# A change to a kernel

A Trainium2 kernel in raw Bass. Each change is traced through the code before it is run; then its result is given, and at the end why.

## The inputs

From the reference program:

~~~python
D_MODEL = 1024
BATCH = 1
SEQ = 256
DEPTH = 2
N_META = 16
N_EVEN = (DEPTH + 1) // 2
N_ODD = DEPTH // 2
EPS = 1e-5
D_SSD = D_MODEL // 2
SSD_HEADDIM = 64
SSD_HEADS = D_SSD // SSD_HEADDIM
SSD_GROUPS = 2
SSD_STATE = 128
SSD_CONV = 5
SSD_CHUNK = 128
SSD_CONV_DIM = D_SSD + 2 * SSD_GROUPS * SSD_STATE
D_DIFF = D_MODEL // 2
DIFF_HEADDIM = 64
DIFF_HEADS = D_DIFF // (2 * DIFF_HEADDIM)
ROPE_THETA = 500000.0
ROPE_DIM = DIFF_HEADDIM // 4
Q_BLOCK = 128
IN_AB = D_SSD + SSD_CONV_DIM + 2 * SSD_HEADS + 3 * D_DIFF
D_HYENA = D_MODEL
HYENA_SHORT = 3
HYENA_BANDS = 16
HYENA_EMB = 2 * HYENA_BANDS + 1
HYENA_FILTER_WIDTH = 64
HYENA_SHIFT = 0.05
HYENA_TARGET = 1e-2
HYENA_FAST_DECAY = 0.3
HYENA_SLOW_DECAY = 1.5
D_FF = 2816
N_EXPERTS = 8
TOP_K = 2
D_FF_EXPERT = 3584
kernel_name = 'hybrid_ssd_diffattn_hyena_moe_encoder'
F32 = jnp.float32
~~~

The reference program's inputs, by name, type and shape:

~~~text
x: float32 [1, 256, 1024]
meta_tokens: float32 [16, 1024]
norm_mix_even: float32 [1, 1024]
w_in_ab: float32 [1, 1024, 3088]
ssd_conv_w: float32 [1, 5, 1024]
ssd_conv_b: float32 [1, 1024]
ssd_a_log: float32 [1, 2, 8]
ssd_dt_bias: float32 [1, 2, 8]
ssd_d: float32 [1, 2, 8]
ssd_norm_w: float32 [1, 512]
diff_lambda: float32 [1, 4, 64]
diff_subln_w: float32 [1, 128]
w_out_ab: float32 [1, 1024, 1024]
norm_ffn_even: float32 [1, 1024]
ffn_w_gate: float32 [1, 1024, 2816]
ffn_w_up: float32 [1, 1024, 2816]
ffn_w_down: float32 [1, 2816, 1024]
norm_mix_odd: float32 [1, 1024]
hy_w_in: float32 [1, 1024, 3072]
hy_b_in: float32 [1, 3072]
hy_conv_w: float32 [1, 3, 3072]
hy_conv_b: float32 [1, 3072]
hy_f_w1: float32 [1, 33, 64]
hy_f_b1: float32 [1, 64]
hy_f_w2: float32 [1, 64, 64]
hy_f_b2: float32 [1, 64]
hy_f_w3: float32 [1, 64, 64]
hy_f_b3: float32 [1, 64]
hy_f_w4: float32 [1, 64, 2048]
hy_f_freq: float32 [1, 3, 64]
hy_skip: float32 [1, 1024]
hy_w_out: float32 [1, 1024, 1024]
hy_b_out: float32 [1, 1024]
norm_ffn_odd: float32 [1, 1024]
moe_router: float32 [1, 1024, 8]
moe_w_gate: float32 [1, 8, 1024, 3584]
moe_w_up: float32 [1, 8, 1024, 3584]
moe_w_down: float32 [1, 8, 3584, 1024]
final_norm: float32 [1024]
~~~

## The kernel

This version passes the check below. Parts that the changes do not touch are left out, as marked.

~~~python
from contextlib import ExitStack
import math
import numpy as np
import concourse.bass as bass
from concourse import mybir
F32 = mybir.dt.float32
F32R = mybir.dt.float32r
BF16 = mybir.dt.bfloat16
I32 = mybir.dt.int32
ALU = mybir.AluOpType
ACT = mybir.ActivationFunctionType
AX = mybir.AxisListType
P = 128
D = 1024
KT = D // P
SEQ = 256
META = 16
T = SEQ + META
TOKS = [(0, P), (P, P), (2 * P, T - 2 * P)]
# ... lines 20 to 29 left out
HY = 3 * D
SHORT = 3
RING = 4
SLOT = 11 * 256
CAP = 128
WIDE = 512
# ... lines 36 to 42 left out
C_NME, C_CW, C_CB, C_SNW, C_SUB, C_NFE, C_NMO, C_BIN, C_SKIP, C_BOUT, C_A = 0, 8, 48, 56, 60, 61, 69, 77, 101, 109, 117
C_HCW, C_HCB, C_NFO, C_FIN, C_B = 128, 200, 224, 232, 240
C_FV = 256
K_SIZES = [("ident", P), ("perm", P), ("cos", T), ("sin", T), ("uf", 3 * T), ("ub", 3 * T), ("cf", 3 * HALF), ("sf", 3 * HALF),
           ("ck", 2 * HALF), ("sk", 2 * HALF), ("ci", 2 * SEQ), ("si", 2 * SEQ), ("wc", KT * 2 * META), ("us", 2 * SEQ), ("iota", CAP), ("tri", NE * NE),
           ("nth", LATER * NE), ("expert", LATER * NE)]
K_AT = {}
_at = 0
for _name, _n in K_SIZES:
# ... lines 52 to 58 stand in the diff
    def put(name, a):
        at, n = K_AT[name]
        c[:a.shape[0], at:at + n] = a.reshape(a.shape[0], n)
    def tiles(a):
        out = np.zeros((3, P) + a.shape[1:], f32)
        out.reshape((3 * P,) + a.shape[1:])[:a.shape[0]] = a
        return out.transpose(1, 0, 2)
    put("ident", np.eye(P, dtype=f32))
    perm = np.zeros((P, P), f32)
    cos = np.ones((P, T), f32)
# ... lines 69 to 72 left out
    for base in (0, 64):
        for i in range(8):
            perm[base + 8 + i, base + i] = -1.0
            perm[base + i, base + 8 + i] = 1.0
            cos[base + i] = cos[base + 8 + i] = np.cos(ang[:, i])
            sin[base + i] = sin[base + 8 + i] = np.sin(ang[:, i])
    put("perm", perm)
# ... lines 80 to 82 left out
    put("uf", tiles((j <= i).astype(f32)))
# ... lines 84 to 107 left out
    deltas = np.abs(np.linspace(lo, hi, D, dtype=f32))
# ... lines 109 to 113 left out
class Steps:
    def __init__(self, eng, chain):
        self.eng, self.chain, self.count, self.i, self.per = eng, chain, {}, None, {}
    def __call__(self, ins, sem=None):
        sem = self.chain if sem is None else sem
        ins.then_inc(sem, 1)
        n = self.count[id(sem)] = self.count.get(id(sem), 0) + 1
        self.eng.wait_ge(sem, n if self.i is None or id(sem) not in self.per else self.per[id(sem)] * self.i + n)
# ... lines 122 to 126 left out
    def end(self, times):
        for s, k in self.per.items():
            assert self.count.get(s, 0) - self.start.get(s, 0) == k, (self.count.get(s, 0), self.start.get(s, 0), k)
            self.count[s] = self.start.get(s, 0) + k * times
        self.i = None
def tile_order():
    order = []
# ... lines 134 to 142 stand in the diff
    add("xs", 0, 3)
    add("cb", 0, 6)
    for s in range(10):
        if s < 8:
            add("row", 2 * s, 2)
        if s < 6:
            add("proj", 12 + 2 * s, 2)
# ... lines 150 to 188 left out
NUMBER = {key: n for n, key in enumerate(ORDER)}
CREDIT = {"hy": 8, "gate": 4, "up": 4}
def trunk(nc, A, out):
    ctx = ExitStack()
    with ctx:
        sems = {}
        def sem(name):
            if name not in sems:
                sems[name] = ctx.enter_context(nc.semaphore(name))
            return sems[name]
# ... lines 199 to 201 left out
        hT = sb("hT", [P, KT, T])
        xn = sb("xn", [P, KT, T])
        sq = sb("sq", [P, KT, T])
        rstd = sb("rstd", [P, T])
# ... lines 206 to 208 left out
        prow = sb("prow", [P, 3, P])
        par = sb("par", [P, 264])
        ones = sb("ones", [P, P])
        eps = sb("eps", [P, 1])
# ... lines 213 to 218 left out
        crd = sb("crd", [P, 16])
# ... lines 220 to 223 left out
        with ExitStack() as early:
            arena = early.enter_context(nc.sbuf_tensor("arena", [P, arena_n], F32))
            ring = early.enter_context(nc.sbuf_tensor("ring", [P, RING, SLOT], F32))
# ... lines 227 to 231 left out
        ring_hi, ring_lo = overlay("ring_hi", 13600, 2, SLOT), overlay("ring_lo", arena_n, RING, SLOT)
# ... lines 233 to 243 left out
        xtk_hi = sb("xtk_hi", [P, 2, D], F32R)
        xtk_lo = sb("xtk_lo", [P, 2, D], F32R)
        ye_hi = sb("ye_hi", [P, D], F32R)
        ye_lo = sb("ye_lo", [P, D], F32R)
# ... lines 248 to 254 left out
        xtk = sq[:].rearrange("p k t -> p (k t)")[:, 0:2 * D].rearrange("p (t d) -> p t d", t=2)
        osb2 = raw[:, 0, :].rearrange("p (t d) -> p t d", t=2)
        def const(name, *dims):
            at, n = K_AT[name]
            a = ktab[:, at:at + n]
            return a.rearrange("p (a b) -> p a b", a=dims[0]) if dims else a
        ident, perm, cosT, sinT = const("ident"), const("perm"), const("cos"), const("sin")
        UF, UB, CF, SF = (const(n, 3) for n in ("uf", "ub", "cf", "sf"))
        CK, SK, CI, SI, US, WC = const("ck", 2), const("sk", 2), const("ci", 2), const("si", 2), const("us", 2), const("wc", KT)
# ... lines 264 to 266 left out
        def area(at, a, b=None, c=None):
            n = a * (b or 1) * (c or 1)
            assert at + n <= arena_n, (at, n)
            v = arena[:, at:at + n]
            if c:
                return v.rearrange("p (a b c) -> p a b c", a=a, b=b)
            return v.rearrange("p (a b) -> p a b", a=a) if b else v
# ... lines 274 to 285 left out
        cat = area(20064, 8, T)
        ysb = area(22240, 4, T)
        dtw = area(23328, 8, 48)
        csr = area(23712, 2, T)
        convt = area(24256, 2, T)
# ... lines 291 to 296 stand in the diff
        osb = area(16256, 4, T)
        stat = area(17344, 24, 4)
        sg = area(11968, 4, T)
        ffp = area(13056, 2, T)
        KR = area(0, 2, D)
        KI = area(2048, 2, D)
        kfb = area(6144, 3, 2 * D)
        KE = area(12288, 2, D)
        KO = area(14336, 2, D)
        win = area(19232, 3, D)
        fw4 = xn[:].rearrange("p k t -> p (k t)")[:, 0:2 * D]
# ... lines 308 to 314 left out
        vtok = area(14864, 3, D)
        YR = area(17936, 2, D)
        YI = area(19984, 2, D)
# ... lines 318 to 320 left out
        def ready(eng, group, k):
            n = NUMBER[(group, k)]
            eng.wait_ge(sem("tile_ready"), n + 1)
            return ps[n % 8]
        def used(group):
            return sem("used_" + group)
        block = ctx.enter_context(nc.Block())
        w_in = A["w_in_ab"][0].rearrange("(k p) n -> p k n", p=P)
        stream = []
        for c in [512 + 256 * b for b in range(4)] + [0, 256] + [1552 + 256 * b for b in range(6)]:
            stream.append((w_in[:, :, c:c + 256], KT))
        w_out = A["w_out_ab"][0].rearrange("(k p) n -> p k n", p=P)
        for b in range(4):
            stream.append((w_out[:, :, 256 * b:256 * b + 256], KT))
        wg0 = A["ffn_w_gate"][0].rearrange("(k p) n -> p k n", p=P)
        wu0 = A["ffn_w_up"][0].rearrange("(k p) n -> p k n", p=P)
        for b in range(FFT // 2):
            stream.append((wg0[:, :, 256 * b:256 * b + 256], KT))
            stream.append((wu0[:, :, 256 * b:256 * b + 256], KT))
        wd0 = A["ffn_w_down"][0].rearrange("(k p) n -> p k n", p=P)
        for b in range(4):
            for half in range(2):
                stream.append((wd0[:, 11 * half:11 * half + 11, 256 * b:256 * b + 256], 11))
        hwi = A["hy_w_in"][0].rearrange("(k p) n -> p k n", p=P)
        for c in [D + 256 * b for b in range(8)] + [256 * b for b in range(4)]:
            stream.append((hwi[:, :, c:c + 256], KT))
        hwo = A["hy_w_out"][0].rearrange("(k p) n -> p k n", p=P)
        for b in range(4):
            stream.append((hwo[:, :, 256 * b:256 * b + 256], KT))
        B_WO, B_FF, B_DN, B_HY, B_HO = 12, 16, 38, 46, 58
        def last_tile(n):
            if n < B_WO:
                return ("proj", 2 * n + 1)
# ... lines 354 to 359 left out
                return ("down", (n - B_DN) // 2 * 2 + (n - B_DN) % 2)
            return ("hy", 2 * (n - B_HY) + 1) if n < B_HO else ("ho", 2 * (n - B_HO) + 1)
        slot_in = [sem(f"slot{i}_in") for i in range(RING)]
        def slot(n, k=KT):
            return ring[:, n % RING, 0:k * 256].rearrange("p (k n) -> p k n", k=k)
# ... lines 365 to 372 stand in the diff
                    (0, C_NFE, A["norm_ffn_even"].rearrange("e (t p) -> (e t) p", p=P)),
                    (0, C_NMO, A["norm_mix_odd"].rearrange("e (t p) -> (e t) p", p=P)),
                    (0, C_BIN, A["hy_b_in"][:, D:].rearrange("e (t p) -> (e t) p", p=P)),
                    (0, C_BIN + 16, A["hy_b_in"][:, 0:D].rearrange("e (t p) -> (e t) p", p=P)),
                    (0, C_SKIP, A["hy_skip"].rearrange("e (t p) -> (e t) p", p=P)),
                    (0, C_BOUT, A["hy_b_out"].rearrange("e (t p) -> (e t) p", p=P)),
                    (1, C_HCB - P, A["hy_conv_b"][:, D:].rearrange("e (t p) -> (e t) p", p=P)),
                    (1, C_HCB - P + 16, A["hy_conv_b"][:, 0:D].rearrange("e (t p) -> (e t) p", p=P)),
                    (1, C_NFO - P, A["norm_ffn_odd"].rearrange("e (t p) -> (e t) p", p=P)),
                    (1, C_FIN - P, A["final_norm"].rearrange("(t p) -> t p", p=P))]
            for k in range(SHORT):
                rows.append((1, 24 * k, A["hy_conv_w"][0, k:k + 1, D:].rearrange("e (t p) -> (e t) p", p=P)))
                rows.append((1, 24 * k + 16, A["hy_conv_w"][0, k:k + 1, 0:D].rearrange("e (t p) -> (e t) p", p=P)))
            for which, at, src in rows:
                sp.dma_start(prow[at:at + src.shape[0], which, :], src).then_inc(sem("param_in"), 16)
# ... lines 388 to 397 stand in the diff
                    sp.dma_start(win, A["k_window"]).then_inc(sem("window_in"), 16)
                    sp.wait_ge(sem("xn2_ready"), KT)
                    sp.dma_start(fw4[0:64, :], A["hy_f_w4"][0]).then_inc(sem("window_in"), 16)
                sp.dma_start(slot(n, k), src).then_inc(slot_in[n % RING], 16)
            sp.wait_ge(sem("hyena_done"), 1)
            def load_gu(j, S, e, s, wait):
                if wait:
                    sp.wait_ge(sem("gu_used"), 4 * S + (j - 3))
                src = moe[("moe_w_gate", "moe_w_up")[j // 2]][0, bass.ds(e, 1), WIDE * (j % 2):WIDE * (j % 2) + WIDE, WIDE * s:WIDE * s + WIDE]
                dst = raw[:, j, :].rearrange("p (k n) -> p k n", k=4)
                sp.dma_start(dst, src.rearrange("e (k p) n -> p (e k) n", p=P)).then_inc(sem(f"unit_in{j}"), 16)
            def load_d(j, S, e, s, wait):
                if wait:
                    sp.wait_ge(sem("d_used"), 2 * S + (j - 1))
                src = moe["moe_w_down"][0, bass.ds(e, 1), WIDE * s + 256 * j:WIDE * s + 256 * j + 256, :]
                dst = raw[:, 4 + j, :].rearrange("p (k n) -> p k n", k=2)
                sp.dma_start(dst, src.rearrange("e (k p) n -> p (e k) n", p=P)).then_inc(sem(f"unit_in{4 + j}"), 16)
# ... lines 415 to 430 left out
            with sp.Fori(1, NE) as i:
                item(i, i, i - 1)
            sp.wait_ge(sem("later_table"), 1)
            more = sp.value_load(tab[0:1, 0:1], min_val=0, max_val=LATER)
            with sp.If(more > 0):
                with sp.Fori(0, more) as j:
                    before = sp.value_load(tab[0:1, bass.ds(j + 1, 1)], min_val=0, max_val=NE - 1)
                    e = sp.value_load(tab[0:1, bass.ds(j + 2, 1)], min_val=0, max_val=NE - 1)
                    item(j + NE, e, before)
            last = sp.value_load(tab[0:1, bass.ds(more + 1, 1)], min_val=0, max_val=NE - 1)
            for j in range(2):
                load_d(j, STAGES * more + (STAGES * NE - 1), last, STAGES - 1, True)
            for half, name in enumerate(("out_ready_dve", "out_ready_act")):
                for tt in range(2):
                    sp.wait_ge(sem(name), tt + 1)
                    c = slice(512 * half, 512 * half + 512)
                    sp.dma_start(out[0, tt * P:(tt + 1) * P, c], osb2[:, tt, c]).then_inc(sem("out_done"), 16)
            sp.wait_ge(sem("out_done"), 64)
        @block.gpsimd
        def _(pool):
            g = Steps(pool, sem("pool_chain"))
# ... lines 452 to 457 stand in the diff
                if h >= 2:
                    pool.wait_ge(sem("m_ready"), h - 1)
                for tt, (t0, n) in enumerate(TOKS):
                    g(nc.gpsimd.tensor_scalar(W1[0:n, h % 2, tt, :], UB[0:n, tt, :], dtw[0:n, 4, 16 * tt + 8 + h:16 * tt + 9 + h],
                                              None, ALU.mult), sem("w1_ready"))
            for j in range(4, 8):
                pool.wait_ge(used("proj"), 12 + j + 1)
                g(nc.gpsimd.tensor_tensor(cat[:, j, :], qk[:, j, :], cosT, ALU.mult), sem("k_by_cos"))
            for lt in range(2):
                pool.wait_ge(sem("kt_scaled"), lt + 1)
                g(nc.gpsimd.tensor_tensor(KO[:, lt, :], kfb[:, lt, 0:D], kfb[:, lt, D:2 * D], ALU.subtract), sem("ko_ready"))
# ... lines 469 to 483 left out
                pool.wait_ge(used("xk"), k + 1)
                at = (slice(None), k % 2, slice(512 * (k // 2), 512 * (k // 2) + 512))
                g(nc.gpsimd.tensor_tensor(xtk_lo[at], xtk[at], xtk_hi[at].bitcast(F32), ALU.subtract), sem("xtk_ready"))
        @block.scalar
# ... lines 488 to 495 stand in the diff
            def sqrt_table():
                a(nc.scalar.activation(crd[:, 9:10], eps[:, 0:1], ACT.Sqrt))
            def root(group, k, n, cols=T, part=slice(0, P), sig="rms_ready"):
                t = ready(act, group, k)
# ... lines 500 to 520 stand in the diff
            act.dma_start(lam_in, A["diff_lambda"].rearrange("e a h -> e (a h)").partition_broadcast(P)).then_inc(sem("dt_in"), 16)
            act.dma_start(d_in, A["ssd_d"].rearrange("e a h -> e (a h)").partition_broadcast(P)).then_inc(sem("dt_in"), 16)
            act.dma_start(ktab[:, K_FIRST:], A["k_table"][:, K_FIRST:]).then_inc(sem("table_in"), 16)
            act.dma_start(sel8[:], A["k_sel8"]).then_inc(sem("table_in"), 16)
            act.dma_start(zpos[:], A["k_zpos"]).then_inc(sem("filter_in"), 16)
# ... lines 526 to 533 left out
            for j in range(8):
                if j == 4:
                    act.wait_ge(sem("dt_raw"), 1)
                    act.wait_ge(sem("dt_in"), 16 * 5)
                    a(nc.scalar.activation(dtw[:, 7, 0:16], a_log, ACT.Exp))
# ... lines 539 to 544 stand in the diff
            for j in range(4):
                t = ready(act, "proj", 8 + j)
                a(nc.scalar.activation(zs[:, j, :], t[:, 0:T], ACT.Silu), used("proj"))
            for k in range(2):
                copy("cs", k, csr[0:HEADS, k, :], HEADS)
            t = ready(act, "cs", 2)
            a(nc.scalar.activation(dtw[:, 6, 0:32], t[:, 0:32], ACT.Copy))
            a(nc.scalar.activation(dtw[0:META, 6, 32:48], t[0:META, 32:48], ACT.Copy), used("cs"))
            for tt, (t0, n) in enumerate(TOKS):
# ... lines 554 to 557 left out
            def decay_rows(h):
                for way, dst in ((0, M[:, h % 4]), (1, RB[:, h % 2])):
                    if way == 1 and h >= 2:
                        act.wait_ge(sem("decay_sum"), h - 1)
                    t = ready(act, "row", 2 * h + way)
                    for tt, (t0, n) in enumerate(TOKS):
                        a(nc.scalar.activation(dst[0:n, tt, :], t[0:n, 0:T], ACT.Relu, scale=-1.0,
                                               bias=dtw[0:n, 6, 16 * tt + 8 * way + h:16 * tt + 8 * way + h + 1]),
                          used("row") if tt == 2 else None)
            def decay_exp(h):
                act.wait_ge(sem("decay_sum"), h + 1)
                a(nc.scalar.activation(M[:, h % 4, 0:2, :], M[:, h % 4, 0:2, :], ACT.Exp, scale=-1.0))
                a(nc.scalar.activation(M[0:META, h % 4, 2, :], M[0:META, h % 4, 2, :], ACT.Exp, scale=-1.0), sem("decay_ready"))
            for s in range(9):
# ... lines 572 to 575 left out
                if s < 6:
                    for j in range(12 + 2 * s, 14 + 2 * s):
                        if j < 16:
                            copy("proj", j, qk[:, j - 12, :], scale=64.0 ** -0.5)
                        elif j < 20:
                            copy("proj", j, qk[:, j - 12, :])
                        else:
                            copy("proj", j, vf[:, j - 20, :])
# ... lines 584 to 586 left out
            a(nc.scalar.activation(sq[:, 0:4, :], ysb, ACT.Square), sem("act_squares"))
            for k in range(2):
                t = ready(act, "gss", k)
                a(nc.scalar.activation(sq[:, 4 + k, :], t[:, 0:T], ACT.Sqrt, bias=eps[:, 0:1], scale=1.0 / 256), used("gss"))
            for tt, (t0, n) in enumerate(TOKS):
# ... lines 592 to 594 left out
            def exps(h):
                for tt, (t0, n) in enumerate(TOKS):
                    for m in range(2):
                        k = 6 * h + 2 * tt + m
                        act.wait_ge(sem("max_ready"), k + 1)
                        t = ready(act, "score", k)
                        if 3 * h + tt >= 2 and m == 0:
                            act.wait_ge(sem("a_ready"), 3 * h + tt - 1)
                        a(nc.scalar.activation(pr[0:n, (3 * h + tt) % 2, m, :], t[0:n, 0:T], ACT.Exp,
                                               bias=stat[0:n, k, 0:1], accum_out=stat[0:n, k, 1:2]), used("score"))
            exps(0)
            for h in range(ATT):
                if h + 1 < ATT:
                    exps(h + 1)
                for kt, (k0, n) in enumerate(TOKS):
                    copy("at", 3 * h + kt, aT[0:n, h % 2, kt, :], n)
            act.wait_ge(used("o"), ATT)
            a(nc.scalar.activation(sq[:, 0:4, :], osb, ACT.Square), sem("act_squares"))
            sqrt_table()
            for k in range(4):
                t = ready(act, "oss", k)
                a(nc.scalar.activation(sq[:, 4 + k, :], t[:, 0:T], ACT.Sqrt, bias=eps[:, 0:1], scale=1.0 / P), used("oss"))
# ... lines 617 to 619 left out
            def squares(group, s, k, toks=slice(0, T)):
                act.wait_ge(used(group), k + 1)
                a(nc.scalar.activation(sq[:, k, toks], hT[:, k, toks], ACT.Square), sem(s))
            def ring_high(n, i=0, k=KT):
                act.wait_ge(slot_in[n % RING], 16 * (n // RING + 1) + 16 * i)
                nc.scalar.activation((ring_hi if n < B_HY else ring_hi2)[:, n % 2, 0:256 * k], ring[:, n % RING, 0:256 * k], ACT.Copy).then_inc(sem("ring_high"), 1)
# ... lines 626 to 635 left out
            def norm_high(first):
                for k in range(KT):
                    act.wait_ge(sem("xn_plain"), first + k + 1)
                    nc.scalar.activation(xn_hi[:, k, :], xn[:, k, :], ACT.Copy).then_inc(sem("xn_high"), 1)
# ... lines 640 to 691 left out
            def first_tap(i, b):
# ... lines 693 to 701 left out
                a(nc.scalar.activation(o, pad[:, b, 0:T], ACT.Identity, bias=column(C_HCB), scale=column(C_HCW)), sem("tap0_ready"))
# ... lines 703 to 717 left out
            def high_gu(j, S):
                act.wait_ge(sem(f"unit_in{j}"), 16 * S + 16)
                nc.scalar.activation(w_hi[:, j, :], raw[:, j, :], ACT.Copy).then_inc(sem("gu_high"), 1)
            def high_d(j, S):
                act.wait_ge(sem(f"unit_in{4 + j}"), 16 * S + 16)
                nc.scalar.activation(w_hi[:, 4 + j, :], raw[:, 4 + j, :], ACT.Copy).then_inc(sem("d_high"), 1)
# ... lines 724 to 741 left out
            def turned_high(S):
                act.wait_ge(sem("turned"), S + 1)
                nc.scalar.activation(eh_hi[:].rearrange("p a b -> p (a b)"), ps[2][:, :], ACT.Copy).then_inc(sem("eh_high"), 1)
            def gathered_high(i):
                for half in range(2):
                    act.wait_ge(sem("gather_ready"), 2 * i + half + 1)
                    nc.scalar.activation(xg_hi[:, 4 * half:4 * half + 4, :].rearrange("p a b -> p (a b)"), ps[6 + half][:, :],
                                         ACT.Copy).then_inc(sem("xg_high"), 1)
            def result_high(n):
                act.wait_ge(sem("d_used"), 2 * STAGES * n)
                for half in range(2):
                    c = slice(512 * half, 512 * half + 512)
                    nc.scalar.activation(ye_hi[:, c], ps[4 + half][:, :], ACT.Identity, scale=gslot[:, 0:1]).then_inc(sem("ye_high"), 1)
            def scatter_table(i):
                act.wait_ge(sem("sel_turned"), i + 1)
                nc.scalar.activation(SELT[:], ps[3][:, 0:SEQ], ACT.Copy).then_inc(sem("selt_ready"), 1)
                nc.scalar.activation(gslot[:], ps[3][:, SEQ:SEQ + 1], ACT.Copy).then_inc(sem("gslot_ready"), 1)
# ... lines 759 to 795 left out
            for c in range(4):
                act.wait_ge(sem("comb_used"), 4 * more + (4 * NE - 3 + c))
                k = slice(2 * c, 2 * c + 2)
                nc.scalar.activation(sq[:, k, 0:SEQ], hT[:, k, META:T], ACT.Square).then_inc(sem("final_squares"), 1)
            for tt in range(2):
                act.wait_ge(sem("final_ss"), tt + 1)
                nc.scalar.activation(rstd[:, tt:tt + 1], ps[tt][:, 0:1], ACT.Sqrt, bias=eps[:, 0:1], scale=1.0 / D).then_inc(sem("final_root"), 1)
            act.wait_ge(sem("final_rstd"), 1)
            for tt in range(2):
                act.wait_ge(sem("final_turn"), 3 + tt)
                nc.scalar.activation(osb2[:, tt, 512:1024], ps[4 + tt][:, :], ACT.Identity, scale=rstd[:, tt:tt + 1]).then_inc(sem("out_ready_act"), 1)
        @block.vector
        def _(dve):
            v = Steps(dve, sem("dve_chain"))
            V = nc.vector
            def mult_add(out_, in0, scalar, in1, s=None, op0=ALU.mult, op1=ALU.add):
                v(V.scalar_tensor_tensor(out=out_, in0=in0, scalar=scalar, in1=in1, op0=op0, op1=op1), s)
            def norm(group, col, toks=slice(0, T), s=None, weights=par):
                n = toks.stop - toks.start
                dve.wait_ge(used(group), 1)
                v(V.reciprocal(rstd[:, 0:n], rstd[:, 0:n]))
                for k in range(KT):
                    mult_add(xn[:, k, 0:n], hT[:, k, toks], par[:, col + k:col + k + 1], rstd[:, 0:n], s, ALU.mult, ALU.mult)
            def square(lo, hi, s, toks=slice(0, T)):
                v(V.tensor_tensor(sq[:, lo:hi, toks], hT[:, lo:hi, toks], hT[:, lo:hi, toks], ALU.mult), s)
            v(V.memset(xp, 0.0), sem("xp_zero"))
# ... lines 822 to 831 stand in the diff
            v(V.tensor_reduce(lam[:, 0:1], lam_in[:, 0:64], AX.X, ALU.add))
            v(V.tensor_reduce(lam[:, 1:2], lam_in[:, 128:192], AX.X, ALU.add), sem("lam_sums"))
            for odd in range(2):
                r = slice(64 * odd, 64 * odd + 64)
                d2 = d_in[r, :].rearrange("p (w t o) -> p w t o", w=2, o=2)
                v(V.tensor_tensor(dskip[r, :], d2[:, 0, :, odd], d2[:, 1, :, odd], ALU.add))
            for j in range(8):
                if j == 4:
                    t = ready(dve, "dt", 0)
# ... lines 841 to 843 left out
                    mult_add(dtw[:, 1, :], dtw[:, 0, :], -1.0, dtw[:, 0, :], sem("dt_raw"), ALU.mult, ALU.max)
                    dve.wait_ge(sem("dt_log"), 1)
                    mult_add(dtw[:, 4, :], dtw[:, 0, :], 0.0, dtw[:, 3, :], sem("dt_ready"), ALU.max, ALU.add)
                    for tt in range(3):
                        mult_add(dtw[:, 5, 16 * tt:16 * tt + 16], dtw[:, 4, 16 * tt:16 * tt + 16], -1.0, dtw[:, 7, 0:16], sem("a_vec_ready"), ALU.mult, ALU.mult)
                dve.wait_ge(used("proj"), j + 1)
                w = lambda k: par[:, C_CW + 8 * k + j:C_CW + 8 * k + j + 1]
# ... lines 851 to 853 left out
                v(V.tensor_scalar(c, xp[:, j, 0:T], w(0), par[:, C_CB + j:C_CB + j + 1], ALU.mult, ALU.add))
                for k in range(1, CONV):
                    mult_add(c, xp[:, j, k:k + T], w(k), c, sem("conv_ready") if k == CONV - 1 else None)
            def ssd_out(pair):
                t = ready(dve, "y", pair)
                mult_add(ysb[:, pair, :], xbc[:, pair, :], dskip[:, pair:pair + 1], t[:, 0:T], used("y"))
                v(V.tensor_tensor(ysb[:, pair, :], ysb[:, pair, :], zs[:, pair, :], ALU.mult), sem("yz_ready"))
            dve.wait_ge(sem("table_in"), 32)
            for h in range(HEADS):
                m, wt = M[:, h % 4], W[:, h % 2]
                for tt, (t0, n) in enumerate(TOKS):
                    dve.wait_ge(sem("w1_ready"), 3 * h + tt + 1)
                    mult_add(wt[0:n, tt, :], UF[0:n, tt, :], dtw[0:n, 4, 16 * tt + h:16 * tt + h + 1], W1[0:n, h % 2, tt, :])
# ... lines 867 to 881 left out
            for j in range(8):
                t = ready(dve, "rope", j)
# ... lines 884 to 891 left out
            def ssd_norm(g):
                dve.wait_ge(used("gss"), g + 1)
                v(V.reciprocal(sq[:, 4 + g, :], sq[:, 4 + g, :]))
                for k in range(2 * g, 2 * g + 2):
                    mult_add(cat[:, k, :], ysb[:, k, :], par[:, C_SNW + k:C_SNW + k + 1], sq[:, 4 + g, :], sem("cat_ready"), ALU.mult, ALU.mult)
# ... lines 897 to 899 left out
            def row_max(k):
                n = TOKS[(k % 6) // 2][1]
                t = ready(dve, "score", k)
                v(V.tensor_reduce(stat[0:n, k, 0:1], t[0:n, 0:T], AX.X, ALU.max, negate=True), sem("max_ready"))
            def combine(h, tt):
# ... lines 905 to 907 left out
                v(V.reciprocal(stat[0:n, k:k + 2, 2:3], stat[0:n, k:k + 2, 1:2]))
# ... lines 909 to 911 left out
                mult_add(at_[0:n, h % 2, tt, :], pk[:, 1, :], stat[0:n, k + 1, 3:4], pk[:, 0, :], sem("a_ready"))
# ... lines 913 to 930 left out
            for k in range(4):
                dve.wait_ge(used("oss"), k + 1)
                v(V.reciprocal(sq[:, 4 + k, :], sq[:, 4 + k, :]))
                mult_add(cat[:, 4 + k, :], osb[:, k, :], lam[:, 5:6], sq[:, 4 + k, :], sem("cat_ready"), ALU.mult, ALU.mult)
# ... lines 935 to 943 left out
            def ring_low(n, i=0, k=KT):
# ... lines 945 to 947 left out
                V.tensor_tensor(ring_lo[:, n % RING, c], ring[:, n % RING, c], high.bitcast(F32), ALU.subtract).then_inc(sem("ring_split"), 1)
# ... lines 949 to 951 left out
            def split_norm(col, s, first):
                for k in range(KT + 1):
# ... lines 954 to 956 left out
                    if k >= 1:
                        dve.wait_ge(sem("xn_high"), first + k)
                        V.tensor_tensor(xn_lo[:, k - 1, :], xn[:, k - 1, :], xn_hi[:, k - 1, :].bitcast(F32), ALU.subtract).then_inc(sem(s), 1)
# ... lines 960 to 967 left out
            V.memset(crd[:, 2:3], 0.0).then_inc(used("gate"), CREDIT["gate"])
# ... lines 969 to 1004 left out
            for lt, (t0, n) in enumerate(TOKS):
# ... lines 1006 to 1010 left out
                V.memset(crd[:, 6:7], 0.0).then_inc(sem("kt_scaled"), 1)
                if lt < 2:
                    v(V.tensor_tensor(KE[:, lt, :], kfb[:, lt, 0:D], kfb[:, lt, D:2 * D], ALU.add), sem("ke_ready"))
# ... lines 1014 to 1022 left out
            for i, (pp, ts) in enumerate(((P, slice(0, 2)), (META, slice(2, 3)))):
                dve.wait_ge(sem("kabs_ready"), i + 1)
                v(V.tensor_tensor(kfb[0:pp, ts, 0:D], kfb[0:pp, ts, 0:D], kfb[0:pp, ts, D:2 * D], ALU.add), sem("kabs_sum"))
# ... lines 1026 to 1031 left out
            V.memset(crd[:, 4:5], 0.0).then_inc(used("hy"), CREDIT["hy"])
            v.credit(sem("taps_ready"), 8)
            def taps(i, b):
# ... lines 1035 to 1042 left out
                mult_add(o, pad[:, b, 2:2 + T], w2, o, sem("taps_ready"))
# ... lines 1044 to 1068 left out
            for j in range(8):
# ... lines 1070 to 1075 left out
                v(V.tensor_tensor(xn[:, j, 0:SEQ], ytmp[:, 1, :], hyc[:, 16 + j, META:T], ALU.mult), sem("yh_ready"))
            v(V.memset(crd[:, 5:6], 0.0), sem("hyena_done"))
# ... lines 1078 to 1088 left out
            norm("ss4", C_NFO, slice(META, T), sem("xn4_ready"))
# ... lines 1090 to 1220 left out
            for c in range(4):
                add_result(more + NE, c)
                dve.wait_ge(sem("comb_used"), 4 * more + (4 * NE - 3 + c))
                for k in (2 * c, 2 * c + 1):
                    V.tensor_scalar(xn[:, k, 0:SEQ], hT[:, k, META:T], par[:, C_FIN + k:C_FIN + k + 1], None, ALU.mult).then_inc(sem("final_xn"), 1)
            dve.wait_ge(sem("final_root"), 2)
            V.reciprocal(rstd[:, 0:2], rstd[:, 0:2]).then_inc(sem("final_rstd"), 1)
            dve.wait_ge(sem("final_rstd"), 1)
            for tt in range(2):
                dve.wait_ge(sem("final_turn"), tt + 1)
                V.tensor_scalar(osb2[:, tt, 0:512], ps[2 + tt][:, :], rstd[:, tt:tt + 1], None, ALU.mult).then_inc(sem("out_ready_dve"), 1)
        @block.tensor
        def _(pe):
            def open_tile(group, k):
                n = NUMBER[(group, k)]
                if n >= 8:
                    g, j = ORDER[n - 8]
                    if g == "vspec":
                        pe.wait_ge(sem("prod_ready"), 2 * j + 2)
                    else:
                        pe.wait_ge(used(g), j + 1 + CREDIT.get(g, 0))
                return ps[n % 8]
            def close(ins):
                ins.then_inc(sem("tile_ready"), 1)
            def mm(o, l, r, start=True, stop=True):
                return nc.tensor.matmul(o, l, r, start=start, stop=stop)
            def product(o, hi, lo, moving, start, stop):
                mm(o, hi, moving[0], start, False)
                mm(o, hi, moving[1], False, False)
                return mm(o, lo, moving[0], False, stop)
            def split_block(n, k=KT):
                return [a.rearrange("p (k n) -> p k n", k=k) for a in ((ring_hi if n < B_HY else ring_hi2)[:, n % 2, 0:256 * k], ring_lo[:, n % RING, 0:256 * k])]
            def turn(o, src, n=P):
                return nc.tensor.transpose(o, src, ident[0:n, 0:n])
            def arrived(n):
                pe.wait_ge(slot_in[n % RING], 16 * (n // RING + 1))
            def linear(group, j0, n, rhs, cols=T, coming=None):
                arrived(n)
                w = slot(n)
                for j in range(2):
                    o = open_tile(group, j0 + j)
                    for k in range(KT):
                        if coming is not None and j == 0:
                            pe.wait_ge(coming, k + 1)
                        last = mm(o[:, 0:cols], w[:, k, 128 * j:128 * j + 128], rhs[:, k, 0:cols], k == 0, k == KT - 1)
                    close(last)
            def sum_squares(group, k, lo, hi, cols=slice(0, T)):
                o = open_tile(group, k)
                for q in range(lo, hi):
                    last = mm(o[:, 0:cols.stop - cols.start], ones[:], sq[:, q, cols], q == lo, q == hi - 1)
                close(last)
            def add_squares(group, s, k0, n, toks=slice(0, T)):
                o = open_tile(group, 0) if k0 == 0 else ps[NUMBER[(group, 0)] % 8]
                for k in range(k0, k0 + n):
                    pe.wait_ge(sem(s), k + 1)
                    last = mm(o[:, 0:toks.stop - toks.start], ones[:], sq[:, k, toks], k == 0, k == KT - 1)
# ... lines 1277 to 1305 stand in the diff
                    for tt, (t0, m) in enumerate(TOKS):
                        for k in range(KT):
                            last = mm(o[0:m, 16 * tt:16 * tt + 16], xn[:, k, t0:t0 + m], wdt[:, k, :], k == 0, k == KT - 1)
                    close(last)
            pe.wait_ge(sem("a_vec_ready"), 3)
            pe.wait_ge(sem("table_in"), 32)
            for way, U in enumerate((UF, UB)):
                o = open_tile("cs", way)
                for tt, (t0, n) in enumerate(TOKS):
                    last = mm(o[0:HEADS, 0:T], dtw[0:n, 5, 16 * tt + 8 * way:16 * tt + 8 * way + 8], U[0:n, tt, :], tt == 0, tt == 2)
                close(last)
            o = open_tile("cs", 2)
            for tt, (t0, n) in enumerate(TOKS):
                for way, U in enumerate((UF, UB)):
                    for st, (s0, m) in enumerate(TOKS):
                        last = mm(o[0:n, 16 * tt + 8 * way:16 * tt + 8 * way + 8], U[0:m, st, t0:t0 + n],
                                  dtw[0:m, 5, 16 * st + 8 * way:16 * st + 8 * way + 8], st == 0, st == 2)
            close(last)
            pe.wait_ge(sem("xbc_ready"), 8)
            for tt, (t0, n) in enumerate(TOKS):
                o = open_tile("xs", tt)
                for c in range(4):
                    last = turn(o[0:n, P * c:P * c + P], xbc[:, c, t0:t0 + n])
                close(last)
            for g in range(2):
                for tt, (t0, n) in enumerate(TOKS):
                    o = open_tile("cb", 3 * g + tt)
                    close(mm(o[0:n, 0:T], xbc[:, 4 + g, t0:t0 + n], xbc[:, 6 + g, :]))
            pe.wait_ge(used("cs"), 3)
            pe.wait_ge(used("xs"), 3)
            for s in range(10):
                if s < 8:
                    for way in range(2):
                        o = open_tile("row", 2 * s + way)
                        close(mm(o[:, 0:T], sel8[:, P * s:P * s + P], csr[0:HEADS, way, :]))
                if s < 6:
                    linear("proj", 12 + 2 * s, 6 + s, xn)
                if s >= 3 and s % 2 == 1:
                    pair = (s - 3) // 2
                    o = open_tile("y", pair)
                    for h in (2 * pair, 2 * pair + 1):
                        pe.wait_ge(sem("m_ready"), h + 1)
                        r = 64 * (h % 2)
                        for tt, (t0, n) in enumerate(TOKS):
                            last = mm(o[r:r + 64, 0:T], xT[0:n, tt, 64 * h:64 * h + 64], M[0:n, h % 4, tt, :], tt == 0, tt == 2)
                    close(last)
            pe.wait_ge(used("proj"), 24)
# ... lines 1353 to 1359 stand in the diff
                o = open_tile("vt", tt)
                for c in range(4):
                    last = turn(o[0:n, P * c:P * c + P], vf[:, c, t0:t0 + n])
                close(last)
            pe.wait_ge(sem("qk_ready"), 8)
            pe.wait_ge(used("vt"), 3)
            def scores(h):
                for tt, (t0, n) in enumerate(TOKS):
                    for m in range(2):
                        o = open_tile("score", 6 * h + 2 * tt + m)
                        r = slice(64 * m, 64 * m + 64)
                        close(mm(o[0:n, 0:T], qk[r, h, t0:t0 + n], qk[r, 4 + h, :]))
            scores(0)
            for h in range(ATT):
# ... lines 1374 to 1376 left out
                for kt, (k0, m) in enumerate(TOKS):
                    o = open_tile("at", 3 * h + kt)
                    for tt, (t0, n) in enumerate(TOKS):
                        last = turn(o[0:m, t0:t0 + n], at_[0:n, h % 2, tt, k0:k0 + m], n)
                    close(last)
                o = open_tile("o", h)
                pe.wait_ge(used("at"), 3 * h + 3)
# ... lines 1384 to 1390 stand in the diff
                o = open_tile("mlp", k)
                if k:
                    pe.wait_ge(sem("sin_ready"), k)
                close(mm(o[0:64, 0:ZT], fw23[:, k - 1, :] if k else fw1[:], harg[0:64, 3, :] if k else zpos[:]))
            pe.wait_ge(sem("filter_in"), 64)
            pe.wait_ge(sem("cat_ready"), 4)
            filter_layer(0)
            for part in range(2):
                for j in range(4):
                    n = B_WO + j // 2
                    if part == 0:
                        if j % 2 == 0:
                            arrived(n)
                        open_tile("wo", j)
                    o = ps[NUMBER[("wo", j)] % 8]
                    for k in range(4 * part, 4 * part + 4):
                        if j == 0:
                            pe.wait_ge(sem("cat_ready"), k + 1)
                        last = mm(o[:, 0:T], slot(n)[:, k, P * (j % 2):P * (j % 2) + P], cat[:, k, :], k == 0, k == KT - 1)
                    if part:
                        close(last)
# ... lines 1412 to 1421 left out
            def swiglu_columns(i, c):
                for part in range(2):
# ... lines 1424 to 1426 left out
                    for j in range(2):
# ... lines 1428 to 1434 left out
                        close(last)
# ... lines 1436 to 1440 left out
            for b in range(4):
                for half in range(2):
# ... lines 1443 to 1445 left out
                    if half == 0:
                        o2 = [open_tile("down", 2 * b + j) for j in range(2)]
                    for j in range(2):
# ... lines 1449 to 1454 left out
                        if half:
                            close(last)
# ... lines 1457 to 1463 left out
            for k in range(12):
                t0, n = TOKS[k // 4]
                o = open_tile("kt", k)
                close(mm(o[0:n, :], harg[0:64, 3, t0:t0 + n], fw4[0:64, 512 * (k % 4):512 * (k % 4) + 512]))
# ... lines 1468 to 1473 left out
            for k in range(8):
                pe.wait_ge(sem("ke_ready" if k % 4 < 2 else "ko_ready"), 2)
                f = slice(P * (k // 4), P * (k // 4) + P)
                table, src = (CK, KE) if k % 4 < 2 else (SK, KO)
# ... lines 1478 to 1505 left out
            for k in range(6):
                t0, n = TOKS[k // 2]
# ... lines 1508 to 1525 left out
            for b in range(4):
                linear("ho", 2 * b, B_HO + b, xn, SEQ, coming=sem("yh_ready") if b == 0 else None)
# ... lines 1528 to 1684 left out
~~~

## The check

Each version is built for the chip and then run in the instruction-level simulator with its race detector on. The run must end, and the outputs must be finite and agree with the reference within bounds. A version can fail by a data race, a semaphore race, a deadlock, NaN or inf, wrong values, a read of memory that it has not written, or a refusal by the build. The simulator fills memory that was never written with NaN and refuses most reads of bytes that still belong to an earlier tile. The race detector takes semaphore waits and drains, with what follows from them, as order. Queue order serves between TensorE's matmuls and transposes, except in the row-tile case below; on another engine it does not order a compute instruction's write after an earlier compute instruction's read, whatever the distance. It also counts as data races, when nothing orders them, two engines on one PSUM bank and 32-partition quadrant, reads included; two matmuls from different row tiles of one tiling mode into one bank and quadrant; and two Pool instructions in which different Q7 cores both read or both write the same 16 partitions, the cores being counted from each operand's start partition. A wait on an engine's compute instruction covers its earlier compute instructions. Most reads of SBUF or PSUM bytes last written under another tensor's name are refused, padding included.

## Change 1, to the kernel above

~~~diff
--- before.py
+++ after.py
@@ -52,7 +52,7 @@
     K_AT[_name] = (_at, _n)
     _at += _n
 K_ALL = _at
-K_FIRST = K_AT["uf"][0]
+K_FIRST = K_AT["perm"][0]
 def shape_constants():
     f32 = np.float32
     c = np.zeros((P, K_ALL), f32)
@@ -134,9 +134,11 @@
     def add(group, first, n=1):
         order.extend((group, k) for k in range(first, first + n))
     add("xin", 0, 5)
+    add("nme", 0)
+    add("ss1", 0)
+    add("proj", 0, 2)
     add("param", 0)
-    add("ss1", 0)
-    add("proj", 0, 4)
+    add("proj", 2, 2)
     add("dt", 0)
     add("proj", 4, 8)
     add("cs", 0, 3)
@@ -291,6 +293,7 @@
         ropet = area(24256, 2, T)
         xtok = area(11904, 2, D)
         mtok = area(13952, D)
+        xsum = area(17344, 4)
         pr = area(11904, 2, 2, T)
         at_ = area(12992, 2, 3, T)
         aT = area(14624, 2, 3, T)
@@ -365,8 +368,12 @@
         moe = {n: A[n] for n in ("moe_w_gate", "moe_w_up", "moe_w_down")}
         @block.sync
         def _(sp):
-            rows = [(0, C_NME, A["norm_mix_even"].rearrange("e (t p) -> (e t) p", p=P)),
-                    (0, C_CW, A["ssd_conv_w"].rearrange("e k (t p) -> (e k t) p", p=P)),
+            for tt in range(2):
+                sp.dma_start(xtok[:, tt, :], A["x"][0, tt * P:(tt + 1) * P, :]).then_inc(sem(f"x{tt}_in"), 16)
+            sp.dma_start(prow[C_NME:C_NME + KT, 0, :], A["norm_mix_even"].rearrange("e (t p) -> (e t) p", p=P)).then_inc(sem("nme_in"), 16)
+            for n, (src, k) in enumerate(stream[0:2]):
+                sp.dma_start(slot(n, k), src).then_inc(slot_in[n % RING], 16)
+            rows = [(0, C_CW, A["ssd_conv_w"].rearrange("e k (t p) -> (e k t) p", p=P)),
                     (0, C_CB, A["ssd_conv_b"].rearrange("e (t p) -> (e t) p", p=P)),
                     (0, C_SNW, A["ssd_norm_w"].rearrange("e (t p) -> (e t) p", p=P)),
                     (0, C_SUB, A["diff_subln_w"]),
@@ -388,10 +395,10 @@
             for k, name in enumerate(("hy_f_b1", "hy_f_b2", "hy_f_b3")):
                 sp.dma_start(prow[k:k + 1, 2, 0:64], A[name]).then_inc(sem("param_in"), 16)
             sp.dma_start(prow[3:6, 2, 0:64], A["hy_f_freq"][0]).then_inc(sem("param_in"), 16)
-            assert len(rows) + 4 == 25
-            sp.wait_ge(sem("x_in"), 32)
-            sp.wait_ge(sem("param_in"), 16 * 25)
+            assert len(rows) + 4 == 24
             for n, (src, k) in enumerate(stream):
+                if n < 2:
+                    continue
                 if n >= RING:
                     sp.wait_ge(sem("tile_ready"), NUMBER[last_tile(n - RING)] + 1)
                 if n == B_DN + 4:
@@ -452,6 +459,7 @@
             g(nc.gpsimd.memset(ones[:], 1.0), sem("pool_consts"))
             g(nc.gpsimd.memset(eps[:], EPS), sem("pool_consts"))
             g(nc.gpsimd.memset(zero16[:], 0.0), sem("pool_consts"))
+            g(nc.gpsimd.memset(xsum, 1.0), sem("pool_consts"))
             pool.wait_ge(sem("table_in"), 32)
             for h in range(HEADS):
                 pool.wait_ge(sem("dt_ready"), 1)
@@ -488,8 +496,7 @@
         def _(act):
             a = Steps(act, sem("act_chain"))
             act.dma_start(ktab[:, 0:K_FIRST], A["k_table"][:, 0:K_FIRST]).then_inc(sem("ident_in"), 16)
-            act.dma_start(xtok, A["x"][0].rearrange("(t p) d -> p t d", p=P)).then_inc(sem("x_in"), 16)
-            act.dma_start(mtok[0:META, :], A["meta_tokens"]).then_inc(sem("x_in"), 16)
+            act.dma_start(mtok[0:META, :], A["meta_tokens"]).then_inc(sem("meta_in"), 16)
             def copy(group, k, dst, part=P, cols=slice(0, T), scale=1.0):
                 t = ready(act, group, k)
                 a(nc.scalar.activation(dst, t[0:part, cols], ACT.Copy, scale=scale), used(group))
@@ -500,21 +507,33 @@
                 a(nc.scalar.activation(rstd[:, 0:cols], t[:, 0:cols], ACT.Sqrt, bias=eps[:, 0:1], scale=1.0 / n), used(group))
             def square(lo, hi, toks=slice(0, T)):
                 a(nc.scalar.activation(sq[:, lo:hi, toks], hT[:, lo:hi, toks], ACT.Square), sem("act_squares"))
-            for tt in range(2):
-                for half in range(2):
-                    t = ready(act, "xin", 2 * tt + half)
+            def turned_in(k):
+                t = ready(act, "xin", k)
+                if k < 4:
+                    tt, half = k // 2, k % 2
                     a(nc.scalar.activation(hT[:, 4 * half:4 * half + 4, META + P * tt:META + P * tt + P],
                                            t[:, :].rearrange("p (a b) -> p a b", a=4), ACT.Copy), used("xin"))
-            t = ready(act, "xin", 4)
-            a(nc.scalar.activation(hT[:, :, 0:META], t[:, 0:P].rearrange("p (a b) -> p a b", a=8), ACT.Copy), used("xin"))
-            square(0, 4)
-            t = ready(act, "param", 0)
-            a(nc.scalar.activation(par[:, 0:C_A], t[:, 0:C_A], ACT.Copy))
-            a(nc.scalar.activation(par[:, C_HCW:C_B], t[:, C_HCW:C_B], ACT.Copy))
-            a(nc.scalar.activation(par[0:64, C_FV:C_FV + 6], t[0:64, C_FV:C_FV + 6], ACT.Copy), used("param"))
-            act.wait_ge(sem("pool_consts"), 3)
+                else:
+                    a(nc.scalar.activation(hT[:, :, 0:META], t[:, 0:P].rearrange("p (a b) -> p a b", a=8), ACT.Copy), used("xin"))
+            row_squares = sq[:].rearrange("p k t -> p (k t)")[:, 0:D]
+            act.wait_ge(sem("pool_consts"), 4)
             sqrt_table()
-            root("ss1", 0, D)
+            act.wait_ge(sem("meta_in"), 16)
+            a(nc.scalar.activation(row_squares[0:META, :], mtok[0:META, :], ACT.Square, accum_out=xsum[0:META, 2:3]))
+            act.wait_ge(sem("x0_in"), 16)
+            a(nc.scalar.activation(row_squares, xtok[:, 0, :], ACT.Square, accum_out=xsum[:, 0:1]))
+            turned_in(0)
+            turned_in(1)
+            act.wait_ge(sem("x1_sum"), 1)
+            a(nc.scalar.activation(xsum[:, 0:3], xsum[:, 0:3], ACT.Sqrt, bias=eps[:, 0:1], scale=1.0 / D), sem("x_root"))
+            turned_in(2)
+            turned_in(3)
+            turned_in(4)
+            def parameters():
+                t = ready(act, "param", 0)
+                a(nc.scalar.activation(par[:, C_CW:C_A], t[:, C_CW:C_A], ACT.Copy))
+                a(nc.scalar.activation(par[:, C_HCW:C_B], t[:, C_HCW:C_B], ACT.Copy))
+                a(nc.scalar.activation(par[0:64, C_FV:C_FV + 6], t[0:64, C_FV:C_FV + 6], ACT.Copy), used("param"))
             act.dma_start(wdt[:], w_in[:, :, 1536:1552]).then_inc(sem("dt_in"), 16)
             act.dma_start(dt_bias, A["ssd_dt_bias"].rearrange("e a h -> e (a h)").partition_broadcast(P)).then_inc(sem("dt_in"), 16)
             act.dma_start(a_log, A["ssd_a_log"].rearrange("e a h -> e (a h)").partition_broadcast(P)).then_inc(sem("dt_in"), 16)
@@ -539,6 +558,8 @@
                     a(nc.scalar.activation(dtw[:, 2, :], dtw[:, 1, :], ACT.Exp, scale=-1.0))
                     a(nc.scalar.activation(dtw[:, 3, :], dtw[:, 2, :], ACT.Ln, bias=1.0), sem("dt_log"))
                 copy("proj", j, xp[:, j, 2:2 + T])
+                if j == 0:
+                    parameters()
                 if j >= 1:
                     ssd_silu(j - 1)
             ssd_silu(7)
@@ -822,10 +843,23 @@
             V.memset(crd[:, 0:1], 0.0).then_inc(used("up"), CREDIT["up"])
             V.memset(crd[:, 1:2], 0.0).then_inc(sem("taps_ready"), 8)
             v(V.memset(dtw, 0.0))
+            row_squares = sq[:].rearrange("p k t -> p (k t)")[:, D:2 * D]
+            dve.wait_ge(sem("pool_consts"), 4)
+            dve.wait_ge(sem("x1_in"), 16)
+            v(V.tensor_tensor(row_squares, xtok[:, 1, :], xtok[:, 1, :], ALU.mult))
+            v(V.tensor_reduce(xsum[:, 1:2], row_squares, AX.X, ALU.add), sem("x1_sum"))
+            t = ready(dve, "nme", 0)
+            v(V.tensor_copy(par[:, C_NME:C_NME + KT], t[:, 0:KT]), used("nme"))
+            dve.wait_ge(sem("x_root"), 1)
+            v(V.reciprocal(xsum[:, 0:3], xsum[:, 0:3]))
+            for tt, (t0, n) in enumerate(((META, P), (META + P, P), (0, META))):
+                v(V.tensor_scalar(rstd[0:n, t0:t0 + n], ident[0:n, 0:n], xsum[0:n, tt:tt + 1], None, ALU.mult), sem("rstd_diag"))
             dve.wait_ge(used("xin"), 5)
-            square(4, 8, sem("dve_squares"))
+            t = ready(dve, "ss1", 0)
+            for k in range(KT):
+                mult_add(xn[:, k, :], t[:, 0:T], par[:, C_NME + k:C_NME + k + 1], hT[:, k, :], sem("xn1_ready"), ALU.mult, ALU.mult)
+            V.memset(crd[:, 7:8], 0.0).then_inc(used("ss1"), 1)
             dve.wait_ge(used("param"), 1)
-            norm("ss1", C_NME, s=sem("xn1_ready"))
             dve.wait_ge(sem("dt_in"), 16 * 5)
             v(V.tensor_tensor(lam_in[:, 0:64], lam_in[:, 0:64], lam_in[:, 64:128], ALU.mult))
             v(V.tensor_tensor(lam_in[:, 128:192], lam_in[:, 128:192], lam_in[:, 192:256], ALU.mult))
@@ -1277,29 +1311,37 @@
                 if k0 + n == KT:
                     close(last)
             pe.wait_ge(sem("ident_in"), 16)
-            pe.wait_ge(sem("x_in"), 32)
             for tt in range(2):
+                pe.wait_ge(sem(f"x{tt}_in"), 16)
                 for half in range(2):
                     o = open_tile("xin", 2 * tt + half)
                     for c in range(4):
                         k = 4 * half + c
                         last = turn(o[:, P * c:P * c + P], xtok[:, tt, P * k:P * k + P])
                     close(last)
+            pe.wait_ge(sem("meta_in"), 16)
             o = open_tile("xin", 4)
             for k in range(KT):
                 last = turn(o[:, META * k:META * k + META], mtok[0:META, P * k:P * k + P], META)
             close(last)
-            pe.wait_ge(sem("param_in"), 16 * 25)
-            o = open_tile("param", 0)
-            turn(o[:, 0:C_A], prow[0:C_A, 0, :], C_A)
-            turn(o[:, C_HCW:C_B], prow[0:C_B - P, 1, :], C_B - P)
-            close(turn(o[0:64, C_FV:C_FV + 6], prow[0:6, 2, 0:64], 6))
-            pe.wait_ge(sem("pool_consts"), 3)
-            pe.wait_ge(sem("act_squares"), 1)
-            pe.wait_ge(sem("dve_squares"), 1)
-            sum_squares("ss1", 0, 0, KT)
+            pe.wait_ge(sem("nme_in"), 16)
+            close(turn(open_tile("nme", 0)[:, 0:KT], prow[C_NME:C_NME + KT, 0, :], KT))
+            pe.wait_ge(sem("pool_consts"), 4)
+            o = open_tile("ss1", 0)
+            for tt, (t0, n) in enumerate(((META, P), (META + P, P), (0, META))):
+                pe.wait_ge(sem("rstd_diag"), tt + 1)
+                last = mm(o[:, t0:t0 + n], ones[0:n, :], rstd[0:n, t0:t0 + n])
+            close(last)
+            def parameters():
+                pe.wait_ge(sem("param_in"), 16 * 24)
+                o = open_tile("param", 0)
+                turn(o[:, 0:C_A], prow[0:C_A, 0, :], C_A)
+                turn(o[:, C_HCW:C_B], prow[0:C_B - P, 1, :], C_B - P)
+                close(turn(o[0:64, C_FV:C_FV + 6], prow[0:6, 2, 0:64], 6))
             for n in range(6):
                 linear("proj", 2 * n, n, xn, coming=sem("xn1_ready") if n == 0 else None)
+                if n == 0:
+                    parameters()
                 if n == 1:
                     pe.wait_ge(sem("dt_in"), 16 * 5)
                     o = open_tile("dt", 0)
@@ -1353,7 +1395,7 @@
             for j in range(8):
                 o = open_tile("rope", j)
                 close(mm(o[:, 0:T], perm, qk[:, j, :]))
-            pe.wait_ge(sem("act_squares"), 2)
+            pe.wait_ge(sem("act_squares"), 1)
             for g in range(2):
                 sum_squares("gss", g, 2 * g, 2 * g + 2)
             for tt, (t0, n) in enumerate(TOKS):
@@ -1384,7 +1426,7 @@
                 for kt, (k0, m) in enumerate(TOKS):
                     last = mm(o[:, 0:T], vT[0:m, kt, P * h:P * h + P], aT[0:m, h % 2, kt, :], kt == 0, kt == 2)
                 close(last)
-            pe.wait_ge(sem("act_squares"), 3)
+            pe.wait_ge(sem("act_squares"), 2)
             for k in range(4):
                 sum_squares("oss", k, k, k + 1)
             def filter_layer(k):
~~~

### Trace

1. Hunks in order.
 - `K_FIRST` becomes 128, so `ident_in` covers only ident.
 - `tile_order` adds "nme" and moves "param" after proj 1.
 - `xsum` is arena 17344..17348.
 - SP now loads x (`x0_in`, `x1_in`), the nme rows (`nme_in`) and stream 0 and 1 first; `param_in` totals 24.
 - Pool memsets `xsum` (`pool_consts` 4).
 - ACT loads mtok (`meta_in`), sums squares into `xsum` and takes the root (`x_root`); `parameters()` moves to j == 0.
 - DVE does the sum for tile 1, the nme copy, the diagonal in `rstd`, `xn`, and `used("ss1")`.
 - PE builds ss1 from `ones` and `rstd`; `act_squares` waits drop by one.

2. `K_FIRST`. perm, cos and sin now arrive under `table_in`. Does each reader wait for it? PE waits `table_in` 32 before "cs", ahead of rope; Pool waits 32 at its start; DVE waits 32 before the HEADS loop, ahead of rope. DVE reads `ident` without naming `ident_in`, but `ready(dve, "nme", 0)` waits `tile_ready` 6, and PE waited `ident_in` before any close. That chain orders the read.

3. Tile numbers: xin 0-4, nme 5, ss1 6, proj0 7, proj1 8, param 9, proj2 10, proj3 11, dt 12, proj4 13. PE closes xin five times, nme, ss1, `linear` n=0 (7, 8), `parameters()` (9), `linear` n=1 (10, 11), dt (12). Same order. Recycling: tile 8 (bank 0) waits `used("xin")` 1; param (bank 1) waits 2; tile 13 (bank 5) waits `used("nme")` 1, given by the DVE copy; tile 14 (bank 6) waits `used("ss1")` 1, given by the `crd[:, 7:8]` memset; tile 17 (bank 1) waits `used("param")`. Each `mult_add` reading ss1 goes through `v`, which waits its completion, so the memset increment comes after the reads.

4. Later tiles move one bank on. The lag-of-eight rule is relative, so printed uses through `NUMBER` stay consistent. The MoE part uses fixed banks (`ps[2]`, `ps[3]`, `ps[4 + half]`); the hand-over from ordered tiles to those is left out, so it stays an unseen risk.

5. Can the start hang? PE needs x0, x1, meta and nme DMAs, all issued by SP or ACT without a prior wait. It then waits `rstd_diag` 1. DVE reaches it after `x1_sum`, nme and `x_root`. ACT reaches `x_root` after `pool_consts` 4, `meta_in`, `x0_in`, xin 0 and 1 (`tile_ready` 2) and `x1_sum`. DVE signals `x1_sum` before waiting for nme. No cycle. DVE then waits `used("xin")` 5, which ACT completes by `turned_in(4)`. Then `xn1_ready` 1..8 lets proj 0 run, ACT copies it, PE closes param, and ACT raises `used("param")`, for which DVE waits before dt. PE needs nothing from DVE between proj 0 and param beyond `xn1_ready`. It runs on.

6. `xsum` contents. Pool writes 1.0 to all four columns; ACT and DVE both wait `pool_consts` 4 before writing. ACT's accumulator writes column 2 on rows 0..15 and column 0 on 128 rows; DVE writes column 1. Rows 16..127 of column 2 stay 1.0, so the root of `xsum[:, 0:3]` is finite. The root waits for `x1_sum`; ACT's earlier writes went through `a`. Does `accum_out` replace the old value? The Trainium skill's ScalarE table page says results are added along the free dim into the engine's accumulator, not into the destination. Even were the 1.0 included, it would be 1 against a sum over 1024 elements.

7. Do others hold arena 17344 early? The areas of M, W, W1, RB and xp are left out. Printed writes of M, RB and W1 come after `cs` or `dt_ready`, which follow the diagonal. `stat` is the attention's, far later. `osb` ends at 17344. No printed early writer touches it.

8. sq. ACT's `row_squares` is flat 0..1024, DVE's is 1024..2048, of 2176. Disjoint; the two ACT writes are chained. Later `sq[:, 0:4, :]` squares on ACT overlap DVE's range, but ACT had waited `x1_sum`, raised by the reduce that reads it.

9. xtok gained ACT and DVE readers. Could a later writer of 11904.. overtake them? Writers such as ACT's M come after `cs` and so after `dt_ready` from DVE, which follows `x_root` from ACT and DVE's own read. Ordered. The ACT-issued DMAs for dt_bias, a_log and lam_in now start before DVE reads `xsum`; their addresses are left out.

10. Values. For blocks (16,128), (144,128), (0,16), `rstd[0:n, t0:t0+n]` is ident times 1/rms per row; `ones[0:n, :]` transposed times that diagonal puts 1/rms of token j in column j on all 128 partitions. Columns 0..272 are covered. Three starts hit one bank; by the PSUM page `first_mm` clears bits, not data, and each product is complete alone. Block 0 is x tile 0, block 2 is meta, matching columns 0 and 2. Off-diagonal entries are 0 times a finite number. `xn` = (t · weight) · hT: the same norm. One input is PSUM, the other SBUF, so the operands are legal.

11. Weights. The nme transpose gives `[128, 8]` into `par[:, 0:8]` from `prow` rows 0..7 after `nme_in`. ACT now writes `par` from `C_CW` = 8, disjoint. The param transpose still reads rows 0..116; rows 0..7 are covered by PE's earlier `nme_in` wait, the rest by `param_in` 384. Rows fell from 21 to 20, plus 4, which is 24: the assert holds.

12. Counts. The early `square` on ACT is gone; `act_squares` is now raised first by ysb, then by osb, and PE waits 1 and 2. `dve_squares` has lost its printed producer and its printed waiter together. `rstd` was written by DVE and read by PE; its later writer `root` follows `tile_ready` of much later tiles. The ring: stream 0 and 1 are loaded once, the loop skips them, and n = 4 still waits for `last_tile(0)` = proj 1, number 8.

13. Forecast: no fault appears in the printed lines. The riskiest new access is `xsum`, shared by three engines; `pool_consts` 4, `x1_sum` and `x_root` close it. The remaining doubt is the one-bank shift against fixed banks in the unprinted MoE hand-over. A pass is expected.

Verdict before the run: it passes the check (chance of passing: 80 in 100).

### Result

The version passed the check. It also gave the right result on a Trainium2 chip.

## Why change 1 passed

A near version deadlocked:

~~~text
DeadlockException: Deadlock detected!
simulate(): machine quiescent with 10 timeline(s) still parked — deadlock:
  Core 0: ACT waits for PE, PE waits for ACT.
  The program has branches, so an instruction said to be still to come may never run.
  Core 0: ACT is stuck at I-1515 (Activation, kernel.py:611): tile_ready (Sem108) is 73 and must be >= 74. PE I-5919 (Matmult, kernel.py:1280) would add 1, but comes 2 instructions after I-5917, where PE is stuck; 148 more instructions would add to it.
[cut]
~~~

From that version to this one:

~~~diff
--- before.py
+++ after.py
@@ -1396,5 +1396,5 @@
                 o = open_tile("rope", j)
                 close(mm(o[:, 0:T], perm, qk[:, j, :]))
-            pe.wait_ge(sem("act_squares"), 2)
+            pe.wait_ge(sem("act_squares"), 1)
             for g in range(2):
                 sum_squares("gss", g, 2 * g, 2 * g + 2)
@@ -1427,5 +1427,5 @@
                     last = mm(o[:, 0:T], vT[0:m, kt, P * h:P * h + P], aT[0:m, h % 2, kt, :], kt == 0, kt == 2)
                 close(last)
-            pe.wait_ge(sem("act_squares"), 3)
+            pe.wait_ge(sem("act_squares"), 2)
             for k in range(4):
                 sum_squares("oss", k, k, k + 1)
~~~

The first half of the block hT squares left ACT: `square(0, 4)` was removed, and with it one increment of `act_squares`. Semaphore waits are absolute counts, so each later wait on that semaphore had to drop by one. Among the printed lines two ACT increments remain: the Square of `ysb` makes it 1, the Square of `osb` makes it 2. PE now waits `pe.wait_ge(sem("act_squares"), 1)` before "gss" and 2 before "oss", so each wait is met by the square it needs.

The near version kept 2 and 3. ACT stopped with `tile_ready` at 73, needing 74. Counting tiles in PE's order, "rope" ends at number 72 and "gss" 0 is 73, so ACT was at `t = ready(act, "gss", k)`. The message puts PE at I-5917, two instructions before the Matmult I-5919 that would add 1; the versions differ only in the two `act_squares` waits and the message has PE waiting for ACT, so this is the wait for 2, with `act_squares` at 1 by the printed increments. The second increment comes only after "gss", when `osb` is squared, so ACT waits for PE and PE for ACT. The rule, that a wait is met only when its count is reached, comes from the code; the message shows the cycle. The removed wait for 1 before "ss1" left with its producer.

The trace in hindsight. The forecast was right. Step 12 decided it: ysb raises `act_squares` to 1 and osb to 2, against PE waits of 1 and 2; it recounted correctly but did not say what 2 and 3 would do. One claim in step 9 is unsupported: "now start before DVE reads `xsum`". No printed wait fixes that order: those DMAs follow `turned_in(4)`, while DVE's read follows `x_root`, so either can come first. Step 4's bank shift against the fixed banks and step 7's unprinted areas rested on left-out lines; the simulator pass settles both for the check, and one correct chip run supports them there without proving every timing.

To carry over. When a change removes an instruction that increments a counted semaphore, recount every later absolute wait on that semaphore, and check that each wait's last increment does not itself depend on instructions of the waiting engine that come after the wait.
